# A change to a kernel

A Trainium2 kernel in raw Bass. Each change is traced through the code before it is run; then its result is given, and at the end why.

## The inputs

From the reference program:

~~~python
D_MODEL = 1024
BATCH = 1
SEQ = 256
DEPTH = 2
N_MIXERS = 3
GRID_W = 64
Q_BLOCK = 128
EPS = 1e-6
D_FF = 2816
FFN_RES = 0.5
DIFF_HEAD_DIM = 64
DIFF_HEADS = D_MODEL // (2 * DIFF_HEAD_DIM)
ROPE_THETA = 500000.0
ROPE_DIMS = DIFF_HEAD_DIM // 4
NA_HEAD_DIM = 64
NA_HEADS = D_MODEL // NA_HEAD_DIM
NA_WIN_H = 8
NA_WIN_W = 16
GQA_HEAD_DIM = 64
GQA_Q_HEADS = D_MODEL // GQA_HEAD_DIM
GQA_KV_HEADS = GQA_Q_HEADS // 4
AXIAL_THETA = 10000.0
N_A = len(range(0, DEPTH, N_MIXERS))
N_B = len(range(1, DEPTH, N_MIXERS))
N_C = len(range(2, DEPTH, N_MIXERS))
DEPTH_2 = 1
HEAD_DIM = 64
N_MOBA_HEADS = 8
N_FOX_HEADS = 8
MOBA_WIDTH = N_MOBA_HEADS * HEAD_DIM
FOX_WIDTH = N_FOX_HEADS * HEAD_DIM
MOBA_BLOCK = 256
MOBA_TOPK = 3
Q_CHUNK = 128
ROPE_DIM = HEAD_DIM // 4
D_FF_2 = 11 * D_MODEL // 4
CONV_WIDTH = 3
NORM_EPS = 1e-6
N_BRANCH = 2
NEG_INF = -1e30
IN_SPLITS = (MOBA_WIDTH, MOBA_WIDTH, MOBA_WIDTH, FOX_WIDTH, FOX_WIDTH, FOX_WIDTH, N_FOX_HEADS, N_BRANCH * D_MODEL)
def setup_inputs(seed=0):
    out = dict(first_inputs(seed))
    for name, value in second_inputs(seed + 1).items():
        if name != "x":
            out[name + "_2"] = value
    return out
def setup_inputs(seed=0):
    import zlib
    import numpy as np
    out = dict(_drawn_inputs(seed))
    spreads = {}
    factors = {'attn_norm_g_2': 8.0,
     'b_forget_2': 8.0,
     'b_gate_2': 5.538,
     'moba_q_norm_g_2': 8.0,
     'moba_k_norm_g_2': 8.0,
     'fox_q_norm_g_2': 8.0,
     'fox_k_norm_g_2': 8.0,
     'ffn_norm_g_2': 6.829,
     'ffn_conv_b_2': 8.0}
    for name, (base, spread) in spreads.items():
        noise = np.random.default_rng([zlib.crc32(name.encode()), seed]).standard_normal(out[name].shape)
        drawn = base * np.exp(spread * noise) if base else spread * noise
        out[name] = __import__('jax').numpy.asarray(drawn.astype(out[name].dtype))
    for name, factor in factors.items():
        out[name] = (out[name] * factor).astype(out[name].dtype)
    return out
~~~

## The kernel

This version passes the check below. Parts that the changes do not touch are left out, as marked.

~~~python
from contextlib import ExitStack
import concourse.bass as bass
from concourse import mybir
F32 = mybir.dt.float32
F32R = mybir.dt.float32r
ALU = mybir.AluOpType
ACT = mybir.ActivationFunctionType
AX_X = mybir.AxisListType.X
P = 128
S = 256
NT = S // P
D = 1024
KT = D // P
F = 2816
FC = 256
NCH = F // FC
FT = F // P
RING = 6
DMA2 = 32
UP = KT // 2
EPS = 1e-6
# ... lines 22 to 29 left out
B_ATTN, B_FFN, B_SUB, B_CONV, B_END = 0, 8, 16, 17, 17 + 4 * 22
def build(nc, x, norm_g, ffn1_wg, ffn1_wu, ffn1_wd, ffn2_wg, ffn2_wu, ffn2_wd, diff_w_in, diff_w_out,
# ... lines 32 to 36 left out
    with ctx:
        def sb(name, shape, dt=F32):
            return ctx.enter_context(nc.sbuf_tensor(name, shape, dt))
        def sem(name):
            return ctx.enter_context(nc.semaphore(name))
        raw = sb("raw", [P, RING, 2, 512])
        whi = sb("whi", [P, RING, 2, 512], F32R)
        wlo = sb("wlo", [P, RING, 2, 512], F32R)
# ... lines 45 to 47 left out
        thi = sb("thi", [P, 2, S], F32R)
        tlo = sb("tlo", [P, 2, S], F32R)
        qkv = sb("qkv", [P, NT, 3 * D])
        qT = sb("qT", [P, KT, S])
        kT = sb("kT", [P, KT, S])
        osb = sb("osb", [P, NT, D])
        kT1 = osb[:].rearrange("p t (k s) -> p (t k) s", s=S)
        sqa = sb("sqa", [P, D])
        aux = sb("aux", [P, 8192])
        gpost = sb("gpost", [P, D])
# ... lines 58 to 62 left out
        o_sb = qkv[:, :, 0:D]
# ... lines 64 to 67 left out
        lamp = sb("lamp", [P, 2, HD])
        lam = sb("lam", [P, 8])
# ... lines 70 to 76 stand in the diff
        nmx = sb("nmx", [P, 2, 2])
        rs = sb("rs", [P, NT, 16])
# ... lines 79 to 99 left out
        silu = qkv[:, 0, 0:512].rearrange("p (t c) -> p t c", t=NT)
        hs = qkv[:, 0, 512:1024].rearrange("p (t c) -> p t c", t=NT)
        ug = qkv[:, 0, 1024:2048].rearrange("p (t c) -> p t c", t=NT)
        cv0 = qkv[:, 1, 0:512].rearrange("p (f c) -> p f c", f=2)
        cv1 = qkv[:, 1, 512:1024].rearrange("p (f c) -> p f c", f=2)
        cv2 = qkv[:, 1, 1024:1536].rearrange("p (f c) -> p f c", f=2)
        cv3 = qkv[:, 1, 1536:2048].rearrange("p (f c) -> p f c", f=2)
        nab = aux[:, :].rearrange("p (t h c) -> p t h c", t=NT, h=NAH)
        gates = aux[:, 0:4096].rearrange("p (t c) -> p t c", t=NT)
# ... lines 109 to 112 left out
        ps = ctx.enter_context(nc.psum_tensor("ps", [P, 8, 512], F32))
        Y, Z = 0, 4
        scratch = nc.dram_tensor("rpb_scratch", (240, 127), F32, kind="Internal").ap()
        s_dma = [sem(f"unit_landed{i}") for i in range(RING)]
        s_hi = sem("hi_done")
        s_lo = sem("lo_done")
        s_used = sem("unit_used")
        s_cst = sem("ident_landed")
# ... lines 121 to 128 stand in the diff
        s_gev = sem("gains_ready")
        s_gp = sem("post_gain_landed")
        s_src = sem("xt_source_ready")
        s_tr = sem("xt_transposed")
        s_xh = sem("xt_hi")
        s_xl = sem("xt_lo")
        s_ssx = sem("pre_norm_sum")
        s_rx = sem("pre_norm_rstd")
        s_si = sem("silu_done")
        s_hc = sem("hidden_ready")
        s_ht = sem("hidden_transposed")
        s_hth = sem("hidden_hi")
        s_htl = sem("hidden_lo")
        s_ssy = sem("post_norm_sum")
        s_ry = sem("post_norm_rstd")
# ... lines 144 to 152 left out
        s_mx = sem("max_done")
# ... lines 154 to 189 left out
        s_ug = sem("up_copied")
# ... lines 191 to 193 left out
        s_cc = sem("conv_hidden")
        s_t1 = sem("conv_tap1_half")
        s_si2 = sem("conv_silu")
        s_out = sem("out_written")
        block = ctx.enter_context(nc.Block())
        def bank(b, t=0, w=2):
            return ps[:, b:b + w, :].rearrange("p b c -> p (b c)")
        def used(n0):
            return RING + n0 + 1
        def slot(n0):
            return n0 % RING
# ... lines 205 to 209 left out
        def hi(act, n0, it=0):
            if isinstance(it, int) and n0 + RING * it >= N_UNITS:
                return
            s = slot(n0)
            act.wait_ge(s_dma[s], DMA2 * (n0 // RING + 1) + DMA2 * it)
            act.wait_ge(s_used, n0 + 1 + RING * it)
            nc.scalar.copy(whi[:, s], raw[:, s]).then_inc(s_hi, 1)
        def lo(dve, n0, it=0):
            if isinstance(it, int) and n0 + RING * it >= N_UNITS:
                return
            s = slot(n0)
            dve.wait_ge(s_hi, n0 + 1 + RING * it)
            nc.vector.tensor_tensor(wlo[:, s], raw[:, s], whi[:, s].bitcast(F32), ALU.subtract).then_inc(s_lo, 1)
        def mm3(outs, ahi, alo, s, i, start, stop):
            last = None
            for t in range(NT):
                c = slice(t * P, (t + 1) * P)
                nc.tensor.matmul(outs[t], ahi[:, c], whi[:, s, i], start=start, stop=False)
                nc.tensor.matmul(outs[t], ahi[:, c], wlo[:, s, i], start=False, stop=False)
                last = nc.tensor.matmul(outs[t], alo[:, c], whi[:, s, i], start=False, stop=stop)
# ... lines 230 to 236 stand in the diff
                k = 2 * j + i
                last = mm3([ps[:, b] for b in banks], xhi[:, k], xlo[:, k], s, i, k == 0, k == KT - 1)
            last.then_inc(s_used, 1)
            return last
        def row_unit(pe, n0, it, ahi, alo, base, start, stop):
            s = slot(n0)
            pe.wait_ge(s_lo, RING + n0 + 1 + RING * it)
# ... lines 244 to 276 stand in the diff
                    ins = nc.scalar.copy(xhi[:, 2 * b:2 * b + 2, :].rearrange("p k c -> p (k c)"), ps[:, Z + b])
                else:
                    for i in range(2):
# ... lines 280 to 285 stand in the diff
                if gain is None:
                    ins = nc.vector.tensor_tensor(xlo[:, 2 * b:2 * b + 2, :].rearrange("p k c -> p (k c)"), ps[:, Z + b],
                                                  xhi[:, 2 * b:2 * b + 2, :].rearrange("p k c -> p (k c)").bitcast(F32),
                                                  ALU.subtract)
                else:
                    for i in range(2):
                        ins = nc.vector.scalar_tensor_tensor(
# ... lines 293 to 299 stand in the diff
        def gainB(c0):
            return lambda k: gB[:, c0 + k:c0 + k + 1]
        def gain_sub(k):
            return gB[:, B_SUB:B_SUB + 1]
        def pre_act(act, r):
            for t in range(NT):
                nc.scalar.activation(sqa[:], h[:, t], ACT.Square, accum_out=ssx[:, t:t + 1]).then_inc(s_ssx, 1)
                act.wait_ge(s_ssx, 2 * r + t + 1)
        class Steps:
            def __init__(self, eng, s):
                self.eng, self.s, self.n = eng, s, 0
            def done(self, ins):
                ins.then_inc(self.s, 1)
                self.n += 1
                self.eng.wait_ge(self.s, self.n)
        def rstd(steps, out_, ss, n, factor=1.0):
            g = 1.0 / (factor * factor)
            w = out_.shape[-1]
            steps.done(nc.gpsimd.tensor_scalar(out_, ss, g / n, EPS * g, ALU.mult, ALU.add))
            return nc.gpsimd.tensor_tensor(out_, out_, nh[:, 0:w], ALU.pow)
# ... lines 320 to 333 stand in the diff
            pool.wait_ge(s_kz, 2 * m + 1)
            nc.gpsimd.memset(kT1[0:HD], 0.0).then_inc(s_kz, 1)
# ... lines 336 to 351 stand in the diff
            with eng.Fori(0, NCH - 1 if more else NCH - 2) as it:
                body(it)
# ... lines 354 to 364 left out
        def ffn_sp(sp, n0, wg, wu, wd, gain=None):
            for j in range(UP):
                gu_unit(sp, n0 + j, 0, j, 0, wg, wu)
            with sp.Fori(0, NCH - 1) as it:
                for j in range(UP):
                    gu_unit(sp, n0 + 4 + j, it, j, it + 1, wg, wu)
                for j in range(2):
                    down_unit(sp, n0 + 8 + j, it, wd, it * FC + j * P)
            if gain is not None:
# ... lines 374 to 452 stand in the diff
                for j in range(UP):
                    load(sp, n0 + UP * c + j, 0, lambda dst: [
                        (dst[:, i], w[(2 * j + i) * P:(2 * j + i + 1) * P, c0:c0 + 512]) for i in range(2)])
# ... lines 456 to 467 stand in the diff
        def tops_dve(dve, n0):
            for j in range(UP):
                lo(dve, n0 + RING + j)
        def evac_act(act, m, n0, e, r, order):
# ... lines 472 to 484 stand in the diff
            for j in range(plain):
                pe.wait_ge(s_xl, 4 * r + (first + j) // 2 + 1)
                row_unit(pe, n0 + j, 0, xhi[:, first + j], xlo[:, first + j], base, j == 0, j == kts - 1)
            if early:
                pe.wait_ge(s_xl, 4 * r + (first + kts - 1) // 2 + 1)
# ... lines 490 to 521 left out
        def kT_act(act, m):
            for bk in range(4):
                act.wait_ge(s_qt, 8 * m + 4 + bk + 1)
                nc.scalar.copy(kT1[HD:P, 2 * bk:2 * bk + 2, :].rearrange("p k c -> p (k c)"),
                               ps[HD:P, Y + bk]).then_inc(s_kta, 1)
        def kT_dve(dve, m):
            for bk in range(4):
                dve.wait_ge(s_qt, 8 * m + 4 + bk + 1)
                nc.vector.tensor_copy(kT[0:HD, 2 * bk:2 * bk + 2, :].rearrange("p k c -> p (k c)"),
                                      ps[0:HD, Y + bk]).then_inc(s_ktv, 1)
        def attn_pe(pe, m, kind):
# ... lines 533 to 537 left out
            if kind == "b2":
                pe.wait_ge(s_idr, 2)
# ... lines 540 to 546 stand in the diff
                    o = ps[:, Z + i % 2, c * S:c * S + w]
                    fox = kind == "b2" and p >= 4
                    ins = nc.tensor.matmul(o, qT[:, p, t * P:(t + 1) * P], (kT, kT1)[c][:, p, 0:w], start=True, stop=not fox)
                    if fox:
                        pe.wait_ge(s_fr, 1)
                        ins = nc.tensor.matmul(o, cL[:, t * P:(t + 1) * P], cR[:, 2 * (p - 4) + c, 0:w], start=False, stop=True)
                    if kind == "b2":
                        ins = nc.tensor.matmul(ps[:, Z + i % 2, c * S + t * P:c * S + (t + 1) * P], identr, causr,
                                               start=False, stop=True, skip_group_check=True)
                ins.then_inc(s_sc, 1)
            def turn(i):
                p, t = TASKS[i]
                if i == 0:
                    pe.wait_ge(s_qa, 6 * m + 6)
                    pe.wait_ge(s_qv, 6 * m + 6)
                if kind == "diff":
                    pe.wait_ge(s_a, b + i + 1)
                else:
                    pe.wait_ge(s_ex, 2 * (b + i + 1))
                if i >= 2:
                    pe.wait_ge(s_ate, b + i - 1)
                for c in range(1 if kind == "diff" else 2):
                    for st in range(keys(kind, t)):
                        ins = nc.tensor.transpose(ps[:, Z + 2 + i % 2, (2 * c + st) * P:(2 * c + st + 1) * P],
                                                  ex[:, i % NEX, c, st * P:(st + 1) * P], ident)
                ins.then_inc(s_at, 1)
# ... lines 573 to 623 left out
        def attn_dve(dve, steps, m, kind):
            b = NTASK * m
            def head_sums(t):
# ... lines 627 to 629 left out
                for _ in range(2):
                    ins = nc.vector.tensor_tensor(sso[:, t, 0:8], sso[:, t, 0:8], ri[:, t, 0:8], ALU.mult)
                    if _ == 0:
                        steps.done(ins)
                ins.then_inc(s_ss, 1)
# ... lines 635 to 638 left out
            def normal(t):
                dve.wait_ge(s_pv, b + 8 * (t + 1))
                dve.wait_ge(s_ex, 2 * (b + 8 * (t + 1)))
# ... lines 642 to 651 stand in the diff
                    w = keys(kind, t) * P
# ... lines 653 to 661 left out
                    nc.vector.tensor_reduce(nmx[:, i % 2], sc, AX_X, ALU.max, negate=True).then_inc(s_mx, 1)
# ... lines 663 to 682 left out
        def rope_dve(dve, steps, c0, groups):
            tmp = [qT[:, 0:4, :].rearrange("p k c -> p (k c)")[:, 0:groups * 16].rearrange("p (g c) -> p g c", c=16),
                   qT[:, 4:8, :].rearrange("p k c -> p (k c)")[:, 0:groups * 16].rearrange("p (g c) -> p g c", c=16)]
            for t in range(NT):
# ... lines 687 to 693 left out
                last = nc.vector.tensor_tensor(v[:, :, 0:16], tmp[0], tmp[1], ALU.add)
                if t == 0:
# ... lines 696 to 708 stand in the diff
                    for j in range(2):
                        for t in range(NT):
# ... lines 711 to 734 stand in the diff
                for j in range(2):
                    nc.scalar.activation(cv0[:, j], ps[:, Z + 3, j * S:(j + 1) * S], ACT.Identity,
# ... lines 737 to 757 stand in the diff
            taps = gB[:, B_CONV:B_END].rearrange("p (k f) -> p k f", k=TAPS + 1)
            def conv(c):
# ... lines 760 to 762 left out
                for j in range(2):
                    nc.vector.scalar_tensor_tensor(out=cv0[:, j, 1:S], in0=ps[:, Z + 3, j * S:(j + 1) * S - 1],
                                                   scalar=cw[:, 1, j:j + 1], in1=cv0[:, j, 1:S],
                                                   op0=ALU.mult, op1=ALU.add).then_inc(s_t1, 1)
                for j in range(2):
                    dve.wait_ge(s_t1, 2 * c + 1 + j)
                    ins = nc.vector.scalar_tensor_tensor(out=cv0[:, j, 2:S], in0=ps[:, Z + 3, j * S:(j + 1) * S - 2],
                                                         scalar=cw[:, 0, j:j + 1], in1=cv0[:, j, 2:S],
                                                         op0=ALU.mult, op1=ALU.add)
# ... lines 772 to 786 stand in the diff
        at = 0
        for name, count in (("f0", 66), ("qkv0", 24), ("out0", 8), ("f1", 66), ("f2", 66), ("qkv1", 24), ("out1", 8),
# ... lines 789 to 792 left out
        N_UNITS = ends.get(stage, 450)
# ... lines 794 to 801 stand in the diff
            i, j = POST[q]
            sp.dma_start(gpost[:], norm_g[i, j:j + 1, :].broadcast_to([P, D])).then_inc(s_gp, 16)
        @block.sync
        def _(sp):
# ... lines 806 to 812 stand in the diff
                post_gain(sp, 1)
                row_sp(sp, n["out0"], diff_w_out[0], D)
# ... lines 815 to 824 left out
            if stage >= 7:
# ... lines 826 to 828 left out
                row_sp(sp, n["bra"], w_branch_moba_2[0], 512)
                row_sp(sp, n["out2"], w_out_2[0], D)
# ... lines 831 to 840 stand in the diff
            pool.dma_start(rowsB[B_ATTN:B_ATTN + 8], attn_norm_g_2.rearrange("a (k c) -> (a k) c", c=P)).then_inc(s_rowsB, 16)
            pool.dma_start(rowsB[B_FFN:B_FFN + 8], ffn_norm_g_2.rearrange("a (k c) -> (a k) c", c=P)).then_inc(s_rowsB, 16)
# ... lines 843 to 846 left out
            nc.gpsimd.memset(nh[:], -0.5).then_inc(s_nh, 1)
# ... lines 848 to 895 left out
            if stage >= 7:
# ... lines 897 to 905 left out
                for t in range(NT):
                    pool.wait_ge(s_ss, 2 + 2 * (t + 1))
                    rstd(steps, ro[:, t], sso[:, t], HD).then_inc(s_ro, 1)
# ... lines 909 to 911 left out
        def _(act):
# ... lines 913 to 931 stand in the diff
                    evac_act(act, m, n0, e, r, IN_ORDER)
# ... lines 933 to 935 left out
                tops_act(act, n0 + UP * 5)
# ... lines 937 to 943 stand in the diff
                qkv_act(0, n["qkv0"], 1)
                attn_act(act, 0, "diff")
                act.wait_ge(s_sub, 1)
# ... lines 947 to 980 stand in the diff
                for e in range(4):
                    tops_act(act, n0 + UP * e)
# ... lines 983 to 985 left out
                for k in range(4):
                    if k == 3:
                        act.wait_ge(s_ss, 3)
                    nc.scalar.activation(sq4[k], qkv[:, k // 2, (k % 2) * 1536:(k % 2) * 1536 + D],
                                         ACT.Square).then_inc(s_sq, 1)
# ... lines 991 to 1000 left out
                nc.scalar.copy(cH, ps[:, Y, 0:S]).then_inc(s_fh, 1)
# ... lines 1002 to 1008 left out
                act.wait_ge(s_g, 8)
# ... lines 1010 to 1022 stand in the diff
        def _(dve):
# ... lines 1024 to 1031 stand in the diff
            dve.wait_ge(s_cst2, 16)
            dve.wait_ge(s_rx, 1)
# ... lines 1034 to 1092 left out
            if stage >= 7:
# ... lines 1094 to 1160 left out
                nc.vector.tensor_tensor(cR[:], cB.unsqueeze(1).broadcast_to([P, 8, S]),
                                        head_row.unsqueeze(2).broadcast_to([P, 8, S]), ALU.mult).then_inc(s_fr, 1)
# ... lines 1163 to 1166 left out
                dve.wait_ge(s_used, used(n["brb"] + 3))
                dve.wait_ge(s_sg, 2)
                for t in range(NT):
# ... lines 1170 to 1182 stand in the diff
                    lo(dve, n["out2"] + RING + j)
# ... lines 1184 to 1189 left out
        def _(pe):
            pe.sem_inc(s_used, RING)
# ... lines 1192 to 1198 stand in the diff
            ffn_pe(pe, 0, n["f0"], 0)
# ... lines 1200 to 1306 left out
def kernel(**inputs):
# ... lines 1308 to 1312 left out
    arrays, args = {}, []
    given = [(name, _np.ascontiguousarray(inputs[name])) for name in _INS]
    given.append(("const_pack", constants()))
    for name, a in given:
        arrays[f"in_{name}_dram"] = a
        args.append(nc.dram_tensor(f"in_{name}_dram", a.shape, _mybir.dt.from_np(a.dtype), kind="ExternalInput").ap())
    for i, (shape, dtype) in enumerate(_OUTS):
        dt = _mybir.dt.from_np(_np.dtype(dtype))
        args.append(nc.dram_tensor(f"out_{i}_dram", shape, dt, kind="ExternalOutput").ap())
    build(nc, *args, stage=8)
    r = _run(nc, [arrays], core_ids=[0])
    got = tuple(r.results[0][f"out_{i}_dram"] for i in range(len(_OUTS)))
    return got[0]
~~~

## The check

Each version is built for the chip and then run in the instruction-level simulator with its race detector on. The run must end, and the outputs must be finite and agree with the reference within bounds. A version can fail by a data race, a semaphore race, a deadlock, NaN or inf, wrong values, a read of memory that it has not written, or a refusal by the build. The simulator fills memory that was never written with NaN and refuses most reads of bytes that still belong to an earlier tile. The race detector takes semaphore waits and drains, with what follows from them, as order. Queue order serves between TensorE's matmuls and transposes, except in the row-tile case below; on another engine it does not order a compute instruction's write after an earlier compute instruction's read, whatever the distance. It also counts as data races, when nothing orders them, two engines on one PSUM bank and 32-partition quadrant, reads included; two matmuls from different row tiles of one tiling mode into one bank and quadrant; and two Pool instructions in which different Q7 cores both read or both write the same 16 partitions, the cores being counted from each operand's start partition. A wait on an engine's compute instruction covers its earlier compute instructions. Most reads of SBUF or PSUM bytes last written under another tensor's name are refused, padding included.

## Change 1, to the kernel above

~~~diff
--- before.py
+++ after.py
@@ -70,7 +70,7 @@
         nh = sb("nh", [P, 32])
         ssx = sb("ssx", [P, NT])
         rx = sb("rx", [P, NT])
-        ssy = sb("ssy", [P, NT])
+        ssy = sb("ssy", [P, NT, 2])
         ry = sb("ry", [P, NT])
         sso = sb("sso", [P, NT, 32])
         ro = sb("ro", [P, NT, 32])
@@ -121,8 +121,8 @@
         s_cst2 = sem("consts_landed")
         s_rowsB = sem("rowsB_landed")
         s_idr = sem("f32r_consts_ready")
-        s_yt = sem("first_y_tile_done")
-        s_x = sem("x_landed")
+        s_yt = sem("y_bank_done")
+        s_x = [sem(f"x_landed{t}") for t in range(NT)]
         s_rows = sem("rows_landed")
         s_nh = sem("half_exponent_set")
         s_gT = sem("gains_transposed")
@@ -230,7 +230,7 @@
             return last
         def col_unit(pe, n0, it, j, banks, r=None):
             if r is not None:
-                pe.wait_ge(s_xl, 4 * r + max(j + 1, 2))
+                pe.wait_ge(s_xl, 4 * r + j + 1)
             s = slot(n0)
             pe.wait_ge(s_lo, RING + n0 + 1 + RING * it)
             for i in range(2):
@@ -244,33 +244,42 @@
             for i in range(2):
                 last = mm3([ps[:, base + i], ps[:, base + 2 + i]], ahi, alo, s, i, start, stop)
             last.then_inc(s_used, 1)
-        def last_rows(pe, n0, acts, base):
+        def last_rows(pe, n0, acts, base, ready=None):
             for u in range(2):
                 pe.wait_ge(s_lo, RING + n0 + u + 1)
-            for t in range(NT):
+            for idx in range(4):
+                t, i = idx // 2, idx % 2
                 c = slice(t * P, (t + 1) * P)
                 for u in range(2):
                     ahi, alo = acts[u]
-                    for i in range(2):
-                        o, w = ps[:, base + 2 * t + i], slot(n0 + u)
-                        nc.tensor.matmul(o, ahi[:, c], whi[:, w, i], start=False, stop=False)
-                        nc.tensor.matmul(o, ahi[:, c], wlo[:, w, i], start=False, stop=False)
-                        last = nc.tensor.matmul(o, alo[:, c], whi[:, w, i], start=False, stop=u == 1)
-                    if t == NT - 1:
+                    if idx == 0 and u == 1 and ready is not None:
+                        pe.wait_ge(*ready)
+                    o, w = ps[:, base + idx], slot(n0 + u)
+                    nc.tensor.matmul(o, ahi[:, c], whi[:, w, i], start=False, stop=False)
+                    nc.tensor.matmul(o, ahi[:, c], wlo[:, w, i], start=False, stop=False)
+                    last = nc.tensor.matmul(o, alo[:, c], whi[:, w, i], start=False, stop=u == 1)
+                    if idx == 3:
                         last.then_inc(s_used, 1)
                     elif u == 1:
                         last.then_inc(s_yt, 1)
+        def y_bank(eng, yt, last, idx):
+            if idx < 3:
+                eng.wait_ge(s_yt, 3 * (yt - 1) + idx + 1)
+            else:
+                eng.wait_ge(s_used, used(last))
         def xt_pe(pe, r, src, reverse=False):
             for t in range(NT):
-                if r:
-                    pe.wait_ge(s_src, 2 * (r - 1) + t + 1)
+                if r == 0:
+                    pe.wait_ge(s_x[t], 16)
                 for k in range(KT):
+                    if r and k % 4 == 0:
+                        pe.wait_ge(s_src, 4 * (r - 1) + 2 * t + k // 4 + 1)
                     o = ps[:, Z + k // 2, (k % 2) * S + t * P:(k % 2) * S + (t + 1) * P]
                     a = src[:, t, k * P:(k + 1) * P]
                     ins = nc.tensor.matmul(o, a, flip, start=True, stop=True) if reverse else nc.tensor.transpose(o, a, ident)
                     if t == NT - 1 and k % 2 == 1:
                         ins.then_inc(s_tr, 1)
-        def xt_act(act, r, gain):
+        def xt_act(act, r, gain, late=None):
             for b in range(4):
                 act.wait_ge(s_tr, 4 * r + b + 1)
                 if gain is None:
@@ -280,6 +289,8 @@
                         ins = nc.scalar.activation(xhi[:, 2 * b + i], ps[:, Z + b, i * S:(i + 1) * S], ACT.Copy,
                                                    scale=gain(2 * b + i))
                 ins.then_inc(s_xh, 1)
+                if b == 1 and late is not None:
+                    hi(act, late)
         def xt_dve(dve, r, gain, late=None):
             for b in range(4):
                 dve.wait_ge(s_xh, 4 * r + b + 1)
@@ -293,7 +304,7 @@
                             out=xlo[:, 2 * b + i], in0=ps[:, Z + b, i * S:(i + 1) * S], scalar=gain(2 * b + i),
                             in1=xhi[:, 2 * b + i].bitcast(F32), op0=ALU.mult, op1=ALU.subtract)
                 ins.then_inc(s_xl, 1)
-                if b == 0 and late is not None:
+                if b == 1 and late is not None:
                     lo(dve, late)
         def gainA(layer, j):
             return lambda k: gA[:, (layer * 6 + j) * KT + k:(layer * 6 + j) * KT + k + 1]
@@ -320,14 +331,15 @@
         def pre_pool(pool, steps, r):
             pool.wait_ge(s_ssx, 2 * r + 2)
             rstd(steps, rx[:], ssx[:], D).then_inc(s_rx, 1)
-        def post_act(act, q, yt, last):
-            act.wait_ge(s_yt, yt)
-            for t in range(NT):
-                if t:
-                    act.wait_ge(s_used, used(last))
-                    act.wait_ge(s_ssy, 2 * q + t)
-                nc.scalar.activation(sqa[:], bank(Y + 2 * t), ACT.Square, accum_out=ssy[:, t:t + 1]).then_inc(s_ssy, 1)
-                hi(act, last - 1 + t + RING)
+        def post_act(act, q, yt, last, factor):
+            for idx in range(4):
+                t, i = idx // 2, idx % 2
+                y_bank(act, yt, last, idx)
+                if idx >= 2:
+                    act.wait_ge(s_ssy, 4 * q + idx - 1)
+                nc.scalar.activation(sqa[:, i * 512:(i + 1) * 512], ps[:, Y + idx], ACT.Square,
+                                     scale=D ** -0.5 / factor, accum_out=ssy[:, t, i:i + 1]).then_inc(s_ssy, 1)
+            hi(act, last - 1 + RING)
         def zero_pool(pool, m, r):
             pool.wait_ge(s_rx, r + 1)
             nc.gpsimd.memset(kT[HD:P], 0.0).then_inc(s_kz, 1)
@@ -336,16 +348,21 @@
             pool.wait_ge(s_kz, 2 * m + 2)
         def post_pool(pool, steps, q, factor):
             for t in range(NT):
-                pool.wait_ge(s_ssy, 2 * q + t + 1)
-                rstd(steps, ry[:, t:t + 1], ssy[:, t:t + 1], D, factor).then_inc(s_ry, 1)
+                pool.wait_ge(s_ssy, 4 * q + 2 * t + 2)
+                steps.done(nc.gpsimd.tensor_scalar(ry[:, t:t + 1], ssy[:, t, 0:1], ssy[:, t, 1:2], EPS / (factor * factor),
+                                                   ALU.add, ALU.add))
+                nc.gpsimd.tensor_tensor(ry[:, t:t + 1], ry[:, t:t + 1], nh[:, 0:1], ALU.pow).then_inc(s_ry, 1)
         def post_dve(dve, steps, q, last):
             dve.wait_ge(s_gp, 16 * (q + 1))
             for t in range(NT):
-                dve.wait_ge(s_ssy, 2 * q + t + 1)
-                steps.done(nc.vector.tensor_tensor(osb[:, t], bank(Y + 2 * t), gpost[:], ALU.mult))
+                cols = [slice(0, 512), slice(512, 1024)]
+                for i in range(2):
+                    dve.wait_ge(s_ssy, 4 * q + 2 * t + i + 1)
+                    steps.done(nc.vector.tensor_tensor(osb[:, t, cols[i]], ps[:, Y + 2 * t + i], gpost[:, cols[i]], ALU.mult))
                 dve.wait_ge(s_ry, 2 * q + t + 1)
-                nc.vector.scalar_tensor_tensor(out=h[:, t], in0=osb[:, t], scalar=ry[:, t:t + 1], in1=h[:, t],
-                                               op0=ALU.mult, op1=ALU.add).then_inc(s_src, 1)
+                for i in range(2):
+                    nc.vector.scalar_tensor_tensor(out=h[:, t, cols[i]], in0=osb[:, t, cols[i]], scalar=ry[:, t:t + 1],
+                                                   in1=h[:, t, cols[i]], op0=ALU.mult, op1=ALU.add).then_inc(s_src, 1)
             lo(dve, last - 1 + RING)
         def chunks(eng, n0, body):
             more = n0 + 66 < N_UNITS
@@ -374,79 +391,92 @@
                 post_gain(sp, gain)
             for j in range(2):
                 down_unit(sp, n0 + 64 + j, 0, wd, (NCH - 1) * FC + j * P)
-        def gate_up(pe, n0, it, r=None):
-            for j in range(UP):
-                col_unit(pe, n0 + j, it, j, [Z, Z + 1], r)
-        def down(pe, n0, it, start, stop):
-            for j in range(2):
-                row_unit(pe, n0 + j, it, thi[:, j], tlo[:, j], Y, start and j == 0, stop and j == 1)
+        def gate_up(pe, n0, it, units=range(UP), r=None, base=Z):
+            for j in units:
+                col_unit(pe, n0 + j, it, j, [base, base + 1], r)
+        def ffn_pe_with(pe, f, n0, r, turn):
+            b = 2 * NCH * f
+            gate_up(pe, n0, 0, r=r, base=Y + 2)
+            gate_up(pe, n0 + 4, 0, range(2))
+            turn(0)
+            gate_up(pe, n0 + 4, 0, range(2, UP))
+            def body(it, start):
+                pe.wait_ge(s_htl, b + 2 * it + 2)
+                row_unit(pe, n0 + 8, it, thi[:, 0], tlo[:, 0], Y, start, False)
+                turn(it + 1)
+                row_unit(pe, n0 + 9, it, thi[:, 1], tlo[:, 1], Y, False, False)
+            body(0, True)
+            with pe.Fori(1, NCH - 1) as it:
+                gate_up(pe, n0 + 4, it)
+                body(it, False)
+            pe.wait_ge(s_htl, b + 2 * NCH - 1)
+            last_rows(pe, n0 + 64, [(thi[:, j], tlo[:, j]) for j in range(2)], Y, (s_htl, b + 2 * NCH))
+        def rows_used(eng, n0, c, j):
+            if isinstance(c, int) and c == 0:
+                return
+            eng.wait_ge(s_used, used(n0 + 8 + j) - RING + RING * c)
         def ffn_pe(pe, f, n0, r):
             b = NCH * f
             def hidden_t(c):
                 pe.wait_ge(s_hc, 2 * b + 2 * c + 2)
                 for j in range(2):
                     for t in range(NT):
-                        ins = nc.tensor.transpose(ps[:, Z + 2, j * S + t * P:j * S + (t + 1) * P],
+                        ins = nc.tensor.transpose(ps[:, Z + 2 + j, t * P:(t + 1) * P],
                                                   hs[:, t, j * P:(j + 1) * P], ident)
                 ins.then_inc(s_ht, 1)
-            gate_up(pe, n0, 0, r)
-            hidden_t(0)
-            def body(it, start):
-                gate_up(pe, n0 + 4, it)
-                pe.wait_ge(s_htl, b + it + 1)
-                down(pe, n0 + 8, it, start, False)
-                hidden_t(it + 1)
-            body(0, True)
-            with pe.Fori(1, NCH - 1) as it:
-                body(it, False)
-            pe.wait_ge(s_htl, b + NCH)
-            last_rows(pe, n0 + 64, [(thi[:, j], tlo[:, j]) for j in range(2)], Y)
+            ffn_pe_with(pe, f, n0, r, hidden_t)
         def ffn_act(act, f, n0, r):
             b = NCH * f
-            def swish(last):
+            def swish(last, base=Z):
                 act.wait_ge(s_used, used(last))
                 for t in range(NT):
-                    nc.scalar.activation(silu[:, t], ps[:, Z + t, 0:FC], ACT.Silu, scale=rx[:, t:t + 1]).then_inc(s_si, 1)
-            def hidden(c):
-                act.wait_ge(s_ht, b + c + 1)
-                nc.scalar.copy(thi[:, :, :].rearrange("p f c -> p (f c)"), ps[:, Z + 2]).then_inc(s_hth, 1)
+                    nc.scalar.activation(silu[:, t], ps[:, base + t, 0:FC], ACT.Silu, scale=rx[:, t:t + 1]).then_inc(s_si, 1)
+            def hidden(c, j):
+                if j == 0:
+                    act.wait_ge(s_ht, b + c + 1)
+                rows_used(act, n0, c, j)
+                nc.scalar.copy(thi[:, j], ps[:, Z + 2 + j, 0:S]).then_inc(s_hth, 1)
             for j in range(3):
                 hi(act, n0 + RING + j)
             act.wait_ge(s_rx, r + 1)
-            swish(n0 + 3)
+            swish(n0 + 3, Y + 2)
             hi(act, n0 + RING + 3)
-            hidden(0)
+            hidden(0, 0)
+            hidden(0, 1)
             def body(it):
                 for j in range(3):
                     hi(act, n0 + RING + 4 + j, it)
                 swish(n0 + 7 + RING * it)
-                for j in range(3, 6):
-                    hi(act, n0 + RING + 4 + j, it)
-                hidden(it + 1)
+                hi(act, n0 + RING + 7, it)
+                for j in range(2):
+                    hidden(it + 1, j)
+                    hi(act, n0 + RING + 8 + j, it)
             chunks(act, n0, body)
         def ffn_dve(dve, f, n0):
             b = NCH * f
-            def gated(c):
+            def gated(c, base=Z):
                 for t in range(NT):
                     dve.wait_ge(s_si, 2 * b + 2 * c + t + 1)
-                    nc.vector.scalar_tensor_tensor(out=hs[:, t], in0=ps[:, Z + t, FC:2 * FC], scalar=rx[:, t:t + 1],
+                    nc.vector.scalar_tensor_tensor(out=hs[:, t], in0=ps[:, base + t, FC:2 * FC], scalar=rx[:, t:t + 1],
                                                    in1=silu[:, t], op0=ALU.mult, op1=ALU.mult).then_inc(s_hc, 1)
-            def hidden(c):
-                dve.wait_ge(s_hth, b + c + 1)
-                nc.vector.tensor_tensor(tlo[:, :, :].rearrange("p f c -> p (f c)"), ps[:, Z + 2],
-                                        thi[:, :, :].rearrange("p f c -> p (f c)").bitcast(F32), ALU.subtract).then_inc(s_htl, 1)
+            def hidden(c, j):
+                dve.wait_ge(s_hth, 2 * b + 2 * c + j + 1)
+                nc.vector.tensor_tensor(tlo[:, j], ps[:, Z + 2 + j, 0:S], thi[:, j].bitcast(F32),
+                                        ALU.subtract).then_inc(s_htl, 1)
             for j in range(3):
                 lo(dve, n0 + RING + j)
-            gated(0)
+            gated(0, Y + 2)
             lo(dve, n0 + RING + 3)
-            hidden(0)
+            hidden(0, 0)
+            hidden(0, 1)
             def body(it):
                 for j in range(3):
                     lo(dve, n0 + RING + 4 + j, it)
                 gated(it + 1)
-                for j in range(3, 6):
-                    lo(dve, n0 + RING + 4 + j, it)
-                hidden(it + 1)
+                lo(dve, n0 + RING + 7, it)
+                for j in range(2):
+                    hidden(it + 1, j)
+                    lo(dve, n0 + RING + 8 + j, it)
             chunks(dve, n0, body)
         def chunk_sp(sp, n0, w, cols):
             for c, c0 in enumerate(cols):
@@ -456,12 +486,14 @@
         def row_sp(sp, n0, w, rows):
             for j in range(rows // P):
                 down_unit(sp, n0 + j, 0, w, j * P)
+        def chunk_bank(e):
+            return Y + 2 if e == 0 else Z + 2 * (e % 2)
         def chunk_pe(pe, m, n0, e, units, r=None):
             if e >= 2:
                 pe.wait_ge(s_qa, 6 * m + e - 1)
                 pe.wait_ge(s_qv, 6 * m + e - 1)
             for j in units:
-                col_unit(pe, n0 + UP * e + j, 0, j, [Z + 2 * (e % 2), Z + 2 * (e % 2) + 1], r)
+                col_unit(pe, n0 + UP * e + j, 0, j, [chunk_bank(e), chunk_bank(e) + 1], r)
         def tops_act(act, n0):
             for j in range(UP):
                 hi(act, n0 + RING + j)
@@ -472,13 +504,13 @@
             act.wait_ge(s_used, used(n0 + UP * e + 3))
             if e == 0:
                 act.wait_ge(s_rx, r + 1)
-            nc.scalar.activation(qkv[:, 0, order[e] * 512:(order[e] + 1) * 512], ps[:, Z + 2 * (e % 2)], ACT.Copy,
+            nc.scalar.activation(qkv[:, 0, order[e] * 512:(order[e] + 1) * 512], ps[:, chunk_bank(e)], ACT.Copy,
                                  scale=rx[:, 0:1]).then_inc(s_qa, 1)
         def evac_dve(dve, m, n0, e, r, order):
             dve.wait_ge(s_used, used(n0 + UP * e + 3))
             if e == 0:
                 dve.wait_ge(s_rx, r + 1)
-            nc.vector.tensor_scalar(qkv[:, 1, order[e] * 512:(order[e] + 1) * 512], ps[:, Z + 2 * (e % 2) + 1],
+            nc.vector.tensor_scalar(qkv[:, 1, order[e] * 512:(order[e] + 1) * 512], ps[:, chunk_bank(e) + 1],
                                     rx[:, 1:2], None, ALU.mult).then_inc(s_qv, 1)
         def proj_pe(pe, n0, r, kts, base, first=0, early=True):
             plain = kts - 2 if early else kts
@@ -540,7 +572,9 @@
                 pe.wait_ge(s_g, 8)
             def scores(i):
                 p, t = TASKS[i]
-                if i >= 2:
+                if i >= 2 and kind == "na":
+                    pe.wait_ge(s_mx, b + i - 1)
+                elif i >= 2:
                     pe.wait_ge(s_ex, 2 * (b + i - 1))
                 w = keys(kind, t) * P
                 for c in range(2):
@@ -642,10 +676,12 @@
                 steps.done(nc.vector.reciprocal(ri[:, t], rs[:, t]))
                 scaled(t, ri[:, t], 16)
             def scaled(t, by, groups):
-                nc.vector.tensor_tensor(o_sb[:, t].rearrange("p (g c) -> p g c", g=groups),
-                                        bank(Y + 2 * t).rearrange("p (g c) -> p g c", g=groups),
-                                        by.unsqueeze(2).broadcast_to([P, groups, D // groups]),
-                                        ALU.mult).then_inc(s_src, 1)
+                g = groups // 2
+                for i in range(2):
+                    nc.vector.tensor_tensor(o_sb[:, t, i * 512:(i + 1) * 512].rearrange("p (g c) -> p g c", g=g),
+                                            ps[:, Y + 2 * t + i].rearrange("p (g c) -> p g c", g=g),
+                                            by[:, i * g:(i + 1) * g].unsqueeze(2).broadcast_to([P, g, 512 // g]),
+                                            ALU.mult).then_inc(s_src, 1)
             for i in range(NTASK + 1):
                 if i < NTASK:
                     p, t = TASKS[i]
@@ -696,13 +732,12 @@
                     steps.done(last)
             last.then_inc(s_qr, 1)
         def add_dve(dve, yt, last):
-            dve.wait_ge(s_yt, yt)
-            for t in range(NT):
-                if t:
-                    dve.wait_ge(s_used, used(last))
-                nc.vector.tensor_tensor(h[:, t], h[:, t], bank(Y + 2 * t), ALU.add).then_inc(s_src, 1)
+            for idx in range(4):
+                c = slice((idx % 2) * 512, (idx % 2 + 1) * 512)
+                y_bank(dve, yt, last, idx)
+                nc.vector.tensor_tensor(h[:, idx // 2, c], h[:, idx // 2, c], ps[:, Y + idx], ALU.add).then_inc(s_src, 1)
         def conv_ffn_pe(pe):
-            b, n0 = NCH * 4, n["f4"]
+            n0 = n["f4"]
             def turn(c):
                 pe.wait_ge(s_ug, 2 * c + 2)
                 for g in range(2):
@@ -711,24 +746,13 @@
                             ins = nc.tensor.transpose(ps[:, Z + 2 + g, j * S + t * P:j * S + (t + 1) * P],
                                                       ug[:, t, g * FC + j * P:g * FC + (j + 1) * P], ident)
                 ins.then_inc(s_ut, 1)
-            gate_up(pe, n0, 0, 11)
-            turn(0)
-            def body(it, start):
-                gate_up(pe, n0 + 4, it)
-                pe.wait_ge(s_htl, b + it + 1)
-                down(pe, n0 + 8, it, start, False)
-                turn(it + 1)
-            body(0, True)
-            with pe.Fori(1, NCH - 1) as it:
-                body(it, False)
-            pe.wait_ge(s_htl, b + NCH)
-            last_rows(pe, n0 + 64, [(thi[:, j], tlo[:, j]) for j in range(2)], Y)
+            ffn_pe_with(pe, 4, n0, 11, turn)
         def conv_ffn_act(act):
-            b, n0 = NCH * 4, n["f4"]
-            def copy_up(last):
+            n0 = n["f4"]
+            def copy_up(last, base=Z):
                 act.wait_ge(s_used, used(last))
                 for t in range(NT):
-                    nc.scalar.activation(ug[:, t], ps[:, Z + t], ACT.Copy, scale=rx[:, t:t + 1]).then_inc(s_ug, 1)
+                    nc.scalar.activation(ug[:, t], ps[:, base + t], ACT.Copy, scale=rx[:, t:t + 1]).then_inc(s_ug, 1)
             def conv(c):
                 act.wait_ge(s_ut, c + 1)
                 act.wait_ge(s_cw, c + 1)
@@ -737,21 +761,28 @@
                                          scale=cw[:, 2, j:j + 1], bias=cw[:, 3, j:j + 1]).then_inc(s_c0, 1)
                 act.wait_ge(s_c1, c + 1)
                 nc.scalar.activation(cv1, cv0, ACT.Silu).then_inc(s_si2, 1)
-                act.wait_ge(s_cc, c + 1)
-                nc.scalar.copy(thi[:], cv2).then_inc(s_hth, 1)
+            def hidden(c, j):
+                if j == 0:
+                    act.wait_ge(s_cc, c + 1)
+                rows_used(act, n0, c, j)
+                nc.scalar.copy(thi[:, j], cv2[:, j]).then_inc(s_hth, 1)
             act.wait_ge(s_rx, 8)
             for j in range(3):
                 hi(act, n0 + RING + j)
-            copy_up(n0 + 3)
+            copy_up(n0 + 3, Y + 2)
             hi(act, n0 + RING + 3)
             conv(0)
+            hidden(0, 0)
+            hidden(0, 1)
             def body(it):
                 for j in range(3):
                     hi(act, n0 + RING + 4 + j, it)
                 copy_up(n0 + 7 + RING * it)
-                for j in range(3, 6):
-                    hi(act, n0 + RING + 4 + j, it)
+                hi(act, n0 + RING + 7, it)
                 conv(it + 1)
+                for j in range(2):
+                    hidden(it + 1, j)
+                    hi(act, n0 + RING + 8 + j, it)
             chunks(act, n0, body)
         def conv_ffn_dve(dve, steps):
             b, n0 = NCH * 4, n["f4"]
@@ -772,15 +803,21 @@
                 ins.then_inc(s_c1, 1)
                 dve.wait_ge(s_si2, c + 1)
                 nc.vector.tensor_tensor(cv2, cv1, ps[:, Z + 2].rearrange("p (f c) -> p f c", f=2), ALU.mult).then_inc(s_cc, 1)
-                dve.wait_ge(s_hth, b + c + 1)
-                nc.vector.tensor_tensor(tlo[:], cv2, thi[:].bitcast(F32), ALU.subtract).then_inc(s_htl, 1)
+            def hidden(c, j):
+                dve.wait_ge(s_hth, 2 * b + 2 * c + j + 1)
+                nc.vector.tensor_tensor(tlo[:, j], cv2[:, j], thi[:, j].bitcast(F32), ALU.subtract).then_inc(s_htl, 1)
             for j in range(4):
                 lo(dve, n0 + RING + j)
             conv(0)
+            hidden(0, 0)
+            hidden(0, 1)
             def body(it):
-                for j in range(6):
+                for j in range(4):
                     lo(dve, n0 + RING + 4 + j, it)
                 conv(it + 1)
+                for j in range(2):
+                    hidden(it + 1, j)
+                    lo(dve, n0 + RING + 8 + j, it)
             chunks(dve, n0, body)
             add_dve(dve, 9, n0 + 65)
         n = {}
@@ -794,8 +831,8 @@
         ffn_w = [(ffn1_wg[0], ffn1_wu[0], ffn1_wd[0]), (ffn2_wg[0], ffn2_wu[0], ffn2_wd[0]),
                  (ffn1_wg[1], ffn1_wu[1], ffn1_wd[1]), (ffn2_wg[1], ffn2_wu[1], ffn2_wd[1])]
         POST = [(0, 1), (0, 3), (0, 5), (1, 1), (1, 3), (1, 5)]
-        POST_SRC = [2 * r for r in (1, 3, 4, 5, 7, 8)]
-        FINAL_SRC = {1: 2, 2: 6, 3: 8, 4: 10, 5: 14, 6: 16, 7: 22}.get(stage, 24)
+        POST_SRC = [4 * r for r in (1, 3, 4, 5, 7, 8)]
+        FINAL_SRC = {1: 4, 2: 12, 3: 16, 4: 20, 5: 28, 6: 32, 7: 44}.get(stage, 48)
         def post_gain(sp, q):
             if q >= 1:
                 sp.wait_ge(s_src, POST_SRC[q - 1])
@@ -806,7 +843,7 @@
             sp.dma_start(cst[:, 0:P], const_pack[:, 0:P]).then_inc(s_cst, 16)
             sp.dma_start(rowsA, norm_g.rearrange("i j (k c) -> (i j k) c", c=P)).then_inc(s_rows, 16)
             for t in range(NT):
-                sp.dma_start(h[:, t], x[0, t * P:(t + 1) * P, :]).then_inc(s_x, 16)
+                sp.dma_start(h[:, t], x[0, t * P:(t + 1) * P, :]).then_inc(s_x[t], 16)
             ffn_sp(sp, n["f0"], *ffn_w[0], 0)
             if stage >= 2:
                 chunk_sp(sp, n["qkv0"], diff_w_in[0], [512 * c for c in range(6)])
@@ -831,10 +868,11 @@
             if stage >= 8:
                 up = w_ffn_up_2[0]
                 ffn_sp(sp, n["f4"], up[:, 0:F], up[:, F:2 * F], w_ffn_down_2[0])
-            for t in range(NT):
-                sp.wait_ge(s_src, FINAL_SRC - 1 + t)
-                sp.dma_start(out[0, t * P:(t + 1) * P, :], h[:, t]).then_inc(s_out, 16)
-            sp.wait_ge(s_out, 32)
+            for idx in range(4):
+                t, c = idx // 2, slice((idx % 2) * 512, (idx % 2 + 1) * 512)
+                sp.wait_ge(s_src, FINAL_SRC - 3 + idx)
+                sp.dma_start(out[0, t * P:(t + 1) * P, c], h[:, t, c]).then_inc(s_out, 16)
+            sp.wait_ge(s_out, 64)
         @block.gpsimd
         def _(pool):
             steps = Steps(pool, s_p)
@@ -913,19 +951,21 @@
             act.wait_ge(s_gT, 1)
             nc.scalar.copy(gA[:], ps[:, Y, 0:96]).then_inc(s_gev, 1)
             act.wait_ge(s_gev, 1)
+            act.wait_ge(s_dma[0], DMA2)
+            nc.scalar.copy(whi[:, 0], raw[:, 0]).then_inc(s_hi, 1)
             xt_act(act, 0, gainA(0, 0))
-            for i in range(2):
-                act.wait_ge(s_dma[i], DMA2)
-                nc.scalar.copy(whi[:, i], raw[:, i]).then_inc(s_hi, 1)
+            act.wait_ge(s_dma[1], DMA2)
+            nc.scalar.copy(whi[:, 1], raw[:, 1]).then_inc(s_hi, 1)
             act.wait_ge(s_gT, 2)
             nc.scalar.copy(gB[:], ps[:, Y + 1, 0:B_END]).then_inc(s_gev, 1)
-            act.wait_ge(s_x, 32)
+            for t in range(NT):
+                act.wait_ge(s_x[t], 16)
             pre_act(act, 0)
             for i in range(2, RING):
                 act.wait_ge(s_dma[i], DMA2)
                 nc.scalar.copy(whi[:, i], raw[:, i]).then_inc(s_hi, 1)
             ffn_act(act, 0, n["f0"], 0)
-            post_act(act, 0, 1, n["f0"] + 65)
+            post_act(act, 0, 1, n["f0"] + 65, 0.5)
             def qkv_act(m, n0, r):
                 for e in range(5):
                     tops_act(act, n0 + UP * e)
@@ -937,7 +977,7 @@
                 kT_act(act, m)
                 evac_act(act, m, n0, 5, r, IN_ORDER)
             if stage >= 2:
-                xt_act(act, 1, gainA(0, 2))
+                xt_act(act, 1, gainA(0, 2), n["f0"] + 65 + RING)
                 pre_act(act, 1)
                 act.wait_ge(s_lsum, 1)
                 nc.scalar.activation(lam[:, 2:4], lam[:, 0:2], ACT.Exp).then_inc(s_lexp, 1)
@@ -947,34 +987,34 @@
                 xt_act(act, 2, gain_sub)
                 for j in range(6):
                     hi(act, n["out0"] + RING + j)
-                post_act(act, 1, 2, n["out0"] + 7)
+                post_act(act, 1, 2, n["out0"] + 7, 1.0)
             if stage >= 3:
-                xt_act(act, 3, gainA(0, 4))
+                xt_act(act, 3, gainA(0, 4), n["out0"] + 7 + RING)
                 pre_act(act, 2)
                 ffn_act(act, 1, n["f1"], 2)
-                post_act(act, 2, 3, n["f1"] + 65)
+                post_act(act, 2, 3, n["f1"] + 65, 0.5)
             if stage >= 4:
-                xt_act(act, 4, gainA(1, 0))
+                xt_act(act, 4, gainA(1, 0), n["f1"] + 65 + RING)
                 pre_act(act, 3)
                 ffn_act(act, 2, n["f2"], 3)
-                post_act(act, 3, 4, n["f2"] + 65)
+                post_act(act, 3, 4, n["f2"] + 65, 0.5)
             if stage >= 5:
-                xt_act(act, 5, gainA(1, 2))
+                xt_act(act, 5, gainA(1, 2), n["f2"] + 65 + RING)
                 pre_act(act, 4)
                 qkv_act(1, n["qkv1"], 4)
                 attn_act(act, 1, "na")
                 xt_act(act, 6, None)
                 for j in range(6):
                     hi(act, n["out1"] + RING + j)
-                post_act(act, 4, 5, n["out1"] + 7)
+                post_act(act, 4, 5, n["out1"] + 7, 1.0)
             if stage >= 6:
-                xt_act(act, 7, gainA(1, 4))
+                xt_act(act, 7, gainA(1, 4), n["out1"] + 7 + RING)
                 pre_act(act, 5)
                 ffn_act(act, 3, n["f3"], 5)
-                post_act(act, 5, 6, n["f3"] + 65)
+                post_act(act, 5, 6, n["f3"] + 65, 0.5)
             if stage >= 7:
                 n0, ng = n["qkv2"], n["gates"]
-                xt_act(act, 8, gainB(B_ATTN))
+                xt_act(act, 8, gainB(B_ATTN), n["f3"] + 65 + RING)
                 pre_act(act, 6)
                 act.wait_ge(s_wf, 16)
                 nc.scalar.copy(wfh[:], wf[:]).then_inc(s_wfh, 1)
@@ -1010,13 +1050,13 @@
                 for g in (1, 0):
                     nc.scalar.activation(gates[:, :, g * D:(g + 1) * D], gates[:, :, g * D:(g + 1) * D],
                                          ACT.Sigmoid).then_inc(s_sg, 1)
-                for j in range(8):
+                for j in range(7):
                     hi(act, n["brb"] + RING + j)
-                xt_act(act, 10, None)
-                for j in range(8):
+                xt_act(act, 10, None, n["bra"] + RING + 3)
+                for j in range(7):
                     hi(act, n["out2"] + RING + j)
             if stage >= 8:
-                xt_act(act, 11, gainB(B_FFN))
+                xt_act(act, 11, gainB(B_FFN), n["out2"] + RING + 7)
                 pre_act(act, 7)
                 conv_ffn_act(act)
         @block.vector
@@ -1024,8 +1064,10 @@
             steps = Steps(dve, s_v)
             dve.sem_inc(s_lo, RING)
             dve.wait_ge(s_gev, 1)
+            dve.wait_ge(s_hi, 1)
+            nc.vector.tensor_tensor(wlo[:, 0], raw[:, 0], whi[:, 0].bitcast(F32), ALU.subtract).then_inc(s_lo, 1)
             xt_dve(dve, 0, gainA(0, 0))
-            for i in range(RING):
+            for i in range(1, RING):
                 dve.wait_ge(s_hi, i + 1)
                 nc.vector.tensor_tensor(wlo[:, i], raw[:, i], whi[:, i].bitcast(F32), ALU.subtract).then_inc(s_lo, 1)
             dve.wait_ge(s_cst, 16)
@@ -1170,13 +1212,13 @@
                     steps.done(nc.vector.tensor_tensor(osb[:, t], gates[:, t, D:2 * D], bank(Z + 2 * t), ALU.mult))
                 for j in range(2):
                     lo(dve, n["bra"] + RING + j)
-                dve.wait_ge(s_yt, 7)
-                for t in range(NT):
-                    if t:
-                        dve.wait_ge(s_used, used(n["bra"] + 3))
-                    steps.done(nc.vector.tensor_tensor(sqa[:], gates[:, t, 0:D], bank(Y + 2 * t), ALU.mult))
-                    nc.vector.tensor_tensor(osb[:, t], osb[:, t], sqa[:], ALU.add).then_inc(s_src, 1)
-                    dve.wait_ge(s_src, 18 + t + 1)
+                for idx in range(4):
+                    t, c = idx // 2, slice((idx % 2) * 512, (idx % 2 + 1) * 512)
+                    y_bank(dve, 7, n["bra"] + 3, idx)
+                    if idx >= 2:
+                        dve.wait_ge(s_src, 36 + idx - 1)
+                    steps.done(nc.vector.tensor_tensor(sqa[:, c], gates[:, t, c], ps[:, Y + idx], ALU.mult))
+                    nc.vector.tensor_tensor(osb[:, t, c], osb[:, t, c], sqa[:, c], ALU.add).then_inc(s_src, 1)
                 lo(dve, n["bra"] + RING + 2)
                 xt_dve(dve, 10, None, n["bra"] + RING + 3)
                 for j in range(6):
@@ -1192,7 +1234,6 @@
             pe.wait_ge(s_cst, 16)
             pe.wait_ge(s_rows, 16)
             nc.tensor.transpose(ps[:, Y, 0:96], rowsA, ident[0:96, 0:96]).then_inc(s_gT, 1)
-            pe.wait_ge(s_x, 32)
             xt_pe(pe, 0, h)
             pe.wait_ge(s_rowsB, 80)
             nc.tensor.transpose(ps[:, Y + 1, 0:B_END], rowsB, ident[0:B_END, 0:B_END]).then_inc(s_gT, 1)
~~~

### Trace

1. The hunks, in order.
- `ssy` becomes [P, NT, 2]; `s_x` becomes one semaphore per tile.
- `col_unit`: the `s_xl` wait becomes 4r+j+1.
- `last_rows`: bank-major order over base+0..3, three `s_yt` increments per call, optional `ready` wait; new `y_bank`.
- `xt_pe`: waits `s_x[t]`, and `s_src` per half row; `xt_act` gains a late `hi`; the late `lo` of `xt_dve` moves to b == 1.
- `post_act`, `post_pool`, `post_dve`: per bank; `s_ssy` and `s_src` count 4 per call.
- `gate_up`, `ffn_pe_with`, `rows_used`: chunk 0 goes to Y+2, Y+3; turns are reordered; hidden transposes use Z+2 and Z+3; `s_hth` and `s_htl` count 2 per chunk.
- `chunk_bank(0)` = Y+2.
- `scores`: kind "na" waits on `s_mx`.
- `scaled`, `add_dve`, the conv FFN, the gate mix and the output DMAs: per half.
- Constants, start-up order, `late` arguments.

2. `s_src` counts. `xt_pe(r)` needs 4(r-1)+1..4r. Every producer (`post_dve`, `scaled`, `add_dve`, gate mix) now adds 4, in the order t0/half 0, t0/half 1, t1/half 0, t1/half 1. For r=10 the base is 36, which agrees with `36 + idx - 1`: idx 2 waits for 37, the add that read `sqa[:, 0:512]`. FINAL_SRC 48 gives waits 45..48 and four DMAs give 64. The counts agree.

3. `s_yt`. For yt=1, `y_bank` waits 1, 2, 3, then `used(last)`. In `last_rows` the idx 3 increments of `s_used` come at u=0 and u=1, as two units. Slot n0 is last read at idx 3, u=0, so its release is sound. ScalarE reads Y+0 while TensorE writes Y+1: different banks. VectorE reads bank idx after `s_ssy` 4q+idx+1, by which time ScalarE is on the next bank.

4. Post-norm value. The scale D^-0.5/factor squares to 1/(D·factor²), and adding EPS/factor² reproduces `g / n` and `EPS * g`. `sqa` halves are rewritten at idx 2 and 3 after `s_ssy` 4q+idx-1. Pool `tensor_scalar` takes an fp32 [P,1] pointer in SBUF, with all operands starting at partition 0.

5. Chunk 0 in Y+2, Y+3. Is the previous reader done? `col_unit` j=0 waits `s_xl` 4r+1, which follows `s_tr` 4r+1, which follows `s_src` ≥ 4r-1; the VectorE reads of Y+2 and Y+3 precede that instruction and waited on `s_ssy`. In `add_dve` (r=11) the Y+3 read is increment 44; the `s_xl` increment is a later VectorE instruction and covers it. `row_unit(n0+8, start=True)` writes Y..Y+3 after `s_htl` b+2, which follows `gated(0, Y + 2)` and through `s_si` the swish. Closed.

6. Chunk 1 into Z, Z+1 early. `gate_up(pe, n0 + 4, 0, range(2))` follows unit j=3 of chunk 0, which waited `s_xl` 4r+4. All xt reads of Z..Z+3 are covered.

7. Does the new TensorE order deadlock against `hi`/`lo`? Unit n needs `s_lo` ≥ RING+n+1, that is the `lo` call with argument n; the call with argument n0+RING+j serves unit n0+6+j. Units n0+4, n0+5 are prepared by the previous phase (`last - 1 + RING` and the late one). The late `hi` precedes the late `lo` at b == 1, and its `s_used` wait is met by `last_rows`. ScalarE: `hi` n0+6..8 need `s_used` n0+7..9, that is units n0..n0+2 done; swish needs n0+3; `hi` n0+9 needs the same. TensorE: turn(0) needs `gated(0)`, then units n0+6, n0+7 are ready. Then `hidden(0, j)`, `s_htl` b+2, rows n0+8. No cycle in the prologue.

8. Body it=0. ScalarE `hi` n0+10..12 need units n0+4..6; swish waits unit n0+7; `hi` n0+13 needs n0+7. `hidden(1, 0)` waits `s_ht` b+2 and `rows_used`: used(n0+8) - 6 + 6, unit n0+8. TensorE runs n0+8, turn(1) after `gated(1)`, then n0+9. `hidden(1, 1)` waits unit n0+9, which needs only `lo` n0+9. `hi` n0+14 needs n0+8. For it=1 TensorE needs units n0+10..13, prepared; `s_htl` b+4; n0+14 prepared before `hidden(1, 1)`; n0+15 after it. The last trip is it=9: units n0+58..63, turn(10), then `s_htl` b+21 and b+22. The tail of `chunks` is left out; the increment order of `hi` stays numeric.

9. Is `silu` overwritten while `gated` reads it? swish(1) waits unit n0+7, which TensorE issues after turn(0), which waited `s_hc` for `gated(0)`. This is why turn(0) sits before units 2..3. `gated(1)` writes `hs` after swish(1), after unit n0+7, which covers turn(0)'s reads. In the loop, `gate_up(it)` writes Z, Z+1 after turn(it), which waited for `gated(it)`. Closed.

10. Banks Z+2, Z+3. turn(it+1) follows `s_htl` b+2it+2, so both reads of chunk it are done. ScalarE reads Z+3 while VectorE reads Z+2: the split avoids the collision that the Trainium skill, "PSUM — Partial Sum Buffer", describes for two readers. VectorE reads Z+3 after `s_hth`. `thi[:, j]` write after VectorE's read of chunk c-1: covered by `s_ht`. `tlo[:, j]` write after the row unit's read: through `rows_used` then `s_hth`.

11. Conv FFN. copy_up(1) rewrites `ug` after unit n0+7, which follows turn(0). turn(it+1) rewrites Z+2, Z+3 after `s_htl` b+2it+2, later on VectorE than conv's reads. `conv(c+1)` on ScalarE writes `cv0`, `cv1` after `s_ut` c+2, which follows the same wait. `cv2` is rewritten after `s_si2`, an ScalarE instruction later than the copies; VectorE's own reads are covered through `s_htl`, `s_ut`, `s_si2`. `cw` handling is left out.

12. `hi` counts in stage 7. `range(7)` from brb+6 plus late bra+9: with bra = brb+4 (`s_lo` calls bra+6, +7, +8, late +9), brb+12 = bra+8, contiguous. out2+6..12 plus late out2+13 likewise. At b == 1 the late `hi` bra+9 needs unit bra+3, which the mix waits for at idx 3. After f3, late `hi` sits in `xt_act(8)`. Whether each `xt_dve` call passes `late` is left out.

13. `chunk_bank(0)`. Chunk 1 uses Z+2, Z+3 after unit j=3 waited `s_xl` 4r+4. Chunk 2 waits evac 0. Later writes to Y+2 follow the `s_qa` waits of later chunks. Callers that use `chunk_pe` are left out; a fixed Z bank for chunk 0 there would disagree.

14. `scores` for "na". The write to Z + i%2 now waits `s_mx` b+i-1, the `tensor_reduce` over `sc` of task i-2. This is sound only if for "na" VectorE first adds `nab` from PSUM into SBUF and the exp reads SBUF; lines 653 to 661 and `attn_act` are left out. The count b+i-1 matches one increment per task.

15. gB is read from Y+1 before `hi` 2..5, ahead of any FFN write of Y+1. `hi` 0 waits on `s_dma[0]` alone; `lo` 0 waits `s_hi` 1. Separate `s_x[t]` suits the rule in the Trainium skill, "DMA: Bandwidth & Descriptors", of one semaphore per in-flight buffer. In `post_act`, `ssy` is rewritten after `s_ry` was consumed through `s_src`.

16. Weighing. No printed line shows a fault. The riskiest new accesses are swish(1) over `silu` and `thi[:, 1]`, closed by `turn(0)` before `gate_up(pe, n0 + 4, 0, range(2, UP))` and by `rows_used`. The open points are steps 13 and 14, which rest on unseen lines. The forecast is a pass.

Verdict before the run: it passes the check (chance of passing: 66 in 100).

### Result

The version passed the check.

## Why change 1 passed

A near version failed with a data race:

~~~text
PsumBankConflict: PSUM bank conflict (core 0): DVE READ(ps) and the earlier Activation READ(ps) both use PSUM bank 6, partitions 0-31, and nothing orders them: the earlier instruction is Activation instruction #26 and engine DVE is only synchronized with Activation instructions through #25.
Prior Instruction I-238 : ACT TensorCopy out=[dt.float32r@thi_set+256:[[512, 128], [1, 256]]] in=[dt.float32@ps_set+3328:[[4096, 128], [1, 256]]]  update:S[hidden_hi]++1
[cut]
~~~

From that version to this one:

~~~diff
--- before.py
+++ after.py
@@ -422,5 +422,5 @@
                 for j in range(2):
                     for t in range(NT):
-                        ins = nc.tensor.transpose(ps[:, Z + 2, j * S + t * P:j * S + (t + 1) * P],
+                        ins = nc.tensor.transpose(ps[:, Z + 2 + j, t * P:(t + 1) * P],
                                                   hs[:, t, j * P:(j + 1) * P], ident)
                 ins.then_inc(s_ht, 1)
@@ -436,5 +436,5 @@
                     act.wait_ge(s_ht, b + c + 1)
                 rows_used(act, n0, c, j)
-                nc.scalar.copy(thi[:, j], ps[:, Z + 2, j * S:(j + 1) * S]).then_inc(s_hth, 1)
+                nc.scalar.copy(thi[:, j], ps[:, Z + 2 + j, 0:S]).then_inc(s_hth, 1)
             for j in range(3):
                 hi(act, n0 + RING + j)
@@ -462,5 +462,5 @@
             def hidden(c, j):
                 dve.wait_ge(s_hth, 2 * b + 2 * c + j + 1)
-                nc.vector.tensor_tensor(tlo[:, j], ps[:, Z + 2, j * S:(j + 1) * S], thi[:, j].bitcast(F32),
+                nc.vector.tensor_tensor(tlo[:, j], ps[:, Z + 2 + j, 0:S], thi[:, j].bitcast(F32),
                                         ALU.subtract).then_inc(s_htl, 1)
             for j in range(3):
@@ -1361,5 +1361,5 @@
         dt = _mybir.dt.from_np(_np.dtype(dtype))
         args.append(nc.dram_tensor(f"out_{i}_dram", shape, dt, kind="ExternalOutput").ap())
-    build(nc, *args, stage=1)
+    build(nc, *args, stage=8)
     r = _run(nc, [arrays], core_ids=[0])
     got = tuple(r.results[0][f"out_{i}_dram"] for i in range(len(_OUTS)))
~~~

The easiest place to break was the split of `hidden` into two halves. `ffn_act` copies `hidden(0, 0)` and `hidden(0, 1)` back to back, while `ffn_dve` starts half j after `dve.wait_ge(s_hth, 2 * b + 2 * c + j + 1)`. For j = 0 that wait covers only ScalarE's first copy, so VectorE's first read runs unordered with ScalarE's second copy.

The deciding rule comes from the check and from the Trainium skill, "PSUM — Partial Sum Buffer": two engines may not use one bank and quadrant unordered, reads included, even at disjoint columns. The message agrees with the page.

In the near version both halves sat in `ps[:, Z + 2, j * S:(j + 1) * S]`, bank 4 + 2 = 6. The message names I-238, reading `ps_set+3328` = 6·512 + 256 into `thi_set+256`: the j = 1 copy. The VectorE read is cut from the message; it is likely the j = 0 subtract into `tlo[:, j]`.

This version transposes into `ps[:, Z + 2 + j, t * P:(t + 1) * P]` and reads `ps[:, Z + 2 + j, 0:S]`, so half 0 is bank 6 and half 1 bank 7. The kernel before the change was protected by one whole-bank copy and one `s_hth` wait. On the chip: not run.

The trace in hindsight. Step 10 decided it: ScalarE on Z+3, VectorE on Z+2.

Steps 7, 8, 11, 12, 13 and 14 rested partly on left-out lines: the previous phase's late `lo`, the tail of `chunks`, the `cw` handling, the offset bra = brb+4 (inferred, not printed), the callers of `chunk_pe`, and what the exp reads for "na". The pass settles these for the simulator and its race detector: no deadlock in the `hi`/`lo` order, no mismatch with `chunk_bank`, and no race from the `s_mx` wait in `scores`. It settles nothing about the chip.

To carry over. When one PSUM evacuation shared by ScalarE and VectorE is split into pieces with a semaphore increment each, check which bank each piece lies in: one engine's piece j runs beside the other's piece j+1, and disjoint columns of one bank and quadrant still collide.
